# A change to a kernel

A Trainium2 kernel in Tile. Each change is traced through the code before it is run; then its result is given, and at the end why.

## The inputs

From the reference program:

~~~python
D_MODEL = 1024
BATCH = 1
SEQ = 1024
DEPTH = 1
CTX_LEN = 256
GRID_W = 64
N_HEADS = 16
N_KV_HEADS = 4
GROUP = N_HEADS // N_KV_HEADS
HEAD_DIM = D_MODEL // N_HEADS
ATTN_WIDTH = N_HEADS * HEAD_DIM
KV_WIDTH = N_KV_HEADS * HEAD_DIM
WINDOW = 128
Q_BLOCK = 128
ROPE_BASE = 10000.0
CONV_WIDTH = D_MODEL
CONV_SIZE = 3
N_EXPERTS = 16
EXPERT_FF = D_MODEL
CAPACITY_FACTOR = 2
N_MOD = 6
IN_WIDTH = ATTN_WIDTH + 2 * KV_WIDTH + 3 * CONV_WIDTH + 2 * D_MODEL
EPS = 1e-6
NEG_INF = -1e30
kernel_name = "hybrid_gated_swa_shortconv_ecmoe_dit"
_drawn_inputs = setup_inputs
def setup_inputs(seed: int = 0) -> dict:
    key = jax.random.key(seed)
    ks = jax.random.split(key, 20)
    f32 = jnp.float32
    def nrm(k, shape, scale):
        return jax.random.normal(k, shape, f32) * scale
    return {
        'x': nrm(ks[0], (BATCH, SEQ, D_MODEL), 1.0),
        'c': nrm(ks[1], (BATCH, D_MODEL), 1.0),
        'ctx': nrm(ks[2], (BATCH, CTX_LEN, D_MODEL), 1.0),
        'c_ctx': nrm(ks[3], (D_MODEL,), 1.0),
        'w_mod': nrm(ks[4], (DEPTH, D_MODEL, N_MOD * D_MODEL), 0.5 * D_MODEL ** -0.5),
        'b_mod': nrm(ks[5], (DEPTH, N_MOD * D_MODEL), 0.02),
        'norm1_g': 1.0 + nrm(ks[6], (DEPTH, D_MODEL), 0.02),
        'w_in': nrm(ks[7], (DEPTH, D_MODEL, IN_WIDTH), D_MODEL ** -0.5),
        'attn_sink': nrm(ks[8], (DEPTH, N_KV_HEADS, GROUP), 0.5),
        'conv_w': nrm(ks[9], (DEPTH, CONV_SIZE, CONV_WIDTH), CONV_SIZE ** -0.5),
        'w_proj_attn': nrm(ks[10], (DEPTH, ATTN_WIDTH, D_MODEL), ATTN_WIDTH ** -0.5),
        'w_proj_conv': nrm(ks[11], (DEPTH, CONV_WIDTH, D_MODEL), CONV_WIDTH ** -0.5),
        'w_out': nrm(ks[12], (DEPTH, D_MODEL, D_MODEL), D_MODEL ** -0.5),
        'norm2_g': 1.0 + nrm(ks[13], (DEPTH, D_MODEL), 0.02),
        'w_router': nrm(ks[14], (DEPTH, D_MODEL, N_EXPERTS), D_MODEL ** -0.5),
        'w_exp_gate': nrm(ks[15], (DEPTH, N_EXPERTS, D_MODEL, EXPERT_FF), D_MODEL ** -0.5),
        'w_exp_up': nrm(ks[16], (DEPTH, N_EXPERTS, D_MODEL, EXPERT_FF), D_MODEL ** -0.5),
        'w_exp_down': nrm(ks[17], (DEPTH, N_EXPERTS, EXPERT_FF, D_MODEL), EXPERT_FF ** -0.5),
        'final_norm_g': 1.0 + nrm(ks[18], (D_MODEL,), 0.02),
    }
def setup_inputs(seed=0):
    import zlib
    import numpy as np
    out = dict(_drawn_inputs(seed))
    spreads = {}
    factors = {'ctx': 15.206,
     'b_mod': 2.909,
     'norm1_g': 6.835,
     'attn_sink': 8.0,
     'norm2_g': 43.393,
     'final_norm_g': 8.52,
     'c_ctx': 4.507}
    for name, (base, spread) in spreads.items():
        noise = np.random.default_rng([zlib.crc32(name.encode()), seed]).standard_normal(out[name].shape)
        drawn = base * np.exp(spread * noise) if base else spread * noise
        out[name] = jnp.asarray(drawn.astype(out[name].dtype))
    for name, factor in factors.items():
        out[name] = (out[name] * factor).astype(out[name].dtype)
    return out
~~~

## The kernel

This version passes the check below. Parts that the changes do not touch are left out, as marked.

~~~python
from contextlib import ExitStack, nullcontext
import concourse.bass as bass
import concourse.tile as tile
from concourse import mybir
from concourse._compat import with_exitstack
from concourse.masks import make_identity
F32 = mybir.dt.float32
FR = mybir.dt.float32r
BF = mybir.dt.bfloat16
I32 = mybir.dt.int32
AF = mybir.ActivationFunctionType
OP = mybir.AluOpType
PSUM = bass.MemoryType.PSUM
DRAM = bass.MemoryType.DRAM
T, D, L = 1024, 1024, 256
NT, NK = T // 128, D // 128
# ... lines 17 to 22 left out
def hybrid_layer(ctx, tc, x, c, cx, c_ctx, w_mod, b_mod, norm1_g, w_in, attn_sink, conv_w,
                 w_pa, w_pc, w_out, norm2_g, w_router, w_g, w_u, w_d, final_g,
                 rope, masks, shifts, rconst, out):
    nc = tc.nc
    x, w_mod, w_in = x[0], w_mod[0], w_in[0]
# ... lines 28 to 30 left out
    def mm3(wh, wl, xs, first=True, last=True):
        for i, (o, xh, xl) in enumerate(xs):
            nc.tensor.matmul(o, lhsT=wh, rhs=xh, start=first, stop=False)
        for i, (o, xh, xl) in enumerate(xs):
            nc.tensor.matmul(o, lhsT=wh, rhs=xl, start=False, stop=False)
        for i, (o, xh, xl) in enumerate(xs):
            nc.tensor.matmul(o, lhsT=wl, rhs=xh, start=False, stop=last)
    consts = ctx.enter_context(tc.tile_pool(name="consts", bufs=1))
    ps = ctx.enter_context(tc.tile_pool(name="ps", bufs=1, space=PSUM))
    dram = ctx.enter_context(tc.tile_pool(name="dram", bufs=1, space=DRAM))
    wide = ExitStack()
    def new_wide():
        wide.close()
        return wide.enter_context(tc.tile_pool(name="wide", bufs=1, space=PSUM, side="right", reuse_waits="tile"))
# ... lines 45 to 47 left out
    def psT():
        return ps.tile([128, 512], F32, name="psT", bufs=2)
    banks = ExitStack()
    def new_banks():
        banks.close()
        return banks.enter_context(tc.tile_pool(name="banks", bufs=1, space=PSUM, reuse_waits="tile"))
# ... lines 54 to 63 left out
    rowd = dram.tile([4, D], F32, name="rowd")
    hd = dram.tile([T, D], F32, name="hd")
    md = dram.tile([T, D], F32, name="md")
# ... lines 67 to 72 left out
    stage_cm = tc.tile_pool(name="stage", bufs=1)
    stage = stage_cm.__enter__()
    hx_cm = tc.tile_pool(name="hx", bufs=1)
    hxp = hx_cm.__enter__()
    for kh, th in ((0, 0), (1, 1), (0, 1), (1, 0)):
        for hl in range(2):
            hxp.tile([128, 4, 512], F32, name=f"x{hl}{kh}{th}")
    X = {}
    xc_cm = tc.tile_pool(name="xc", bufs=1, side="right")
    xcp = xc_cm.__enter__()
# ... lines 83 to 85 left out
    def x_dma(t):
        if t < 4:
            if t % 2 == 0:
                xts[t] = hxp.tile([128, 2, D], F32, name=("x011", "x111")[t // 2])
                xts[t], xts[t + 1] = xts[t][:, 0], xts[t][:, 1]
        elif t < 6:
            xts[t] = qk.tile([128, D], F32, name=("v2", "t2")[t - 4])
        elif t < NT:
            if t == 6:
                xts[6] = xcp.tile([128, 2, D], F32, name="hcl")
                xts[6], xts[7] = xts[6][:, 0], xts[6][:, 1]
        else:
            xts[t] = xcp.tile([128, D], F32, name="xt", bufs=2)
# ... lines 99 to 101 left out
    def mod_load(n):
        jb, s = n // 2, 1 - n % 2
        pool, tag = ((qk, "wq3"), (qk, "wq2"), (qk, "q2"), (xcp, "hch"),
                     (xcp, "hcl"), (qk, "wq3"), (qk, "q2"), (xcp, "hch"))[n]
        wms[n] = pool.tile([128, NK, 256], F32, name=tag)
        src = w_mod[:, s * 1024 + jb * 256:s * 1024 + jb * 256 + 256].rearrange("(k p) f -> p k f", p=128)
        for part in ((slice(0, 4), slice(4, 8)) if n == 0 else (slice(0, 8),)):
            nc.sync.dma_start(out=wms[n][:, part], in_=src[:, part])
    crow = xcp.tile([16, 128], F32, name="crow")
    rows = stage.tile([48, 128], F32, name="gs", bufs=2)
    bm = b_mod.rearrange("o (j k p) -> (o j k) p", p=128, k=8)
# ... lines 113 to 122 left out
    identr = consts.tile([128, 128], FR, name="identr")
    nc.vector.tensor_copy(out=identr, in_=ident0)
    ident = identr.bitcast(F32)
    nhalf = consts.tile([128, 16], F32, name="nhalf")
# ... lines 127 to 132 left out
    prow = psT()
    nc.tensor.transpose(prow[:, 0:16], crow, ident[0:16, 0:16])
    sf = stage.tile([128, 2, NK], F32, name="sf")
    sil = xcp.tile([128, NK, 4], FR, name="sil")
    nc.scalar.activation(out=sf, in_=prow[:, 0:16].rearrange("p (j k) -> p j k", j=2), func=AF.Silu)
    nc.vector.tensor_copy(out=sil[:, :, 0:2], in_=sf.rearrange("p j k -> p k j"))
    nc.vector.tensor_tensor(out=sil[:, :, 2:4], in0=sf.rearrange("p j k -> p k j"), in1=sil[:, :, 0:2].bitcast(F32),
                            op=OP.subtract)
    for i in range(8):
        nc.tensor.matmul(pw[:, 0:512], lhsT=warm[:, 0:128], rhs=warm, start=True, stop=True)
    mA = stage.tile([128, NK, 2], F32, name="mA")
    mS = stage.tile([128, NK, 2], F32, name="mS")
    cols = stage.tile([128, 48], F32, name="cols")
    bsc1 = stage.tile([128, NK], F32, name="bsc1")
# ... lines 147 to 153 stand in the diff
        nc.sync.dma_start(out=rows[24:48], in_=conv_w.rearrange("o s (k p) -> (o s k) p", p=128))
        nc.sync.dma_start(out=sink, in_=bass.AP(tensor=attn_sink.tensor, offset=attn_sink.offset, ap=[[0, 128], [1, H]]))
        nc.sync.dma_start(out=jsh, in_=shifts)
        nc.sync.dma_start(out=ksh, in_=rconst[:, 408:416])
        prow = psT()
        nc.tensor.transpose(prow[:, 0:48], rows, ident[0:48, 0:48])
# ... lines 160 to 166 stand in the diff
        nc.vector.tensor_copy(out=cols[:, 0:24], in_=prow[:, 0:24])
        nc.vector.tensor_scalar(bsc1, cols[:, 8:16], 1.0, None, op0=OP.add)
    def raw_tile():
        return stage.tile([128, 1024], F32, name="raw", bufs=3)
    def split(src_ap, shape):
        raw = raw_tile()
        hi = stage.tile([128, 1024], FR, name="whi", bufs=2)
        lo = stage.tile([128, 1024], FR, name="wlo", bufs=2)
        nc.sync.dma_start(out=raw.rearrange("p (a b) -> p a b", a=shape), in_=src_ap)
        nc.scalar.copy(out=hi, in_=raw)
        nc.vector.tensor_tensor(out=lo, in0=raw, in1=hi.bitcast(F32), op=OP.subtract)
        return hi.rearrange("p (a b) -> p a b", a=shape), lo.rearrange("p (a b) -> p a b", a=shape)
    def colblock(w, c0):
        return split(w[:, c0:c0 + 128].rearrange("(k p) f -> p k f", p=128), 8)
    hch = xcp.tile([128, NK, L], FR, name="hch")
    hcl = xcp.tile([128, NK, L], FR, name="hcl")
# ... lines 183 to 189 left out
    def norm_sum(t):
        xn = xts[t]
        junk = psA() if t < 4 else qk.tile([128, D], F32, name="t1", bufs=2)
        nc.scalar.activation(out=junk, in_=xn, func=AF.Square, accum_out=ss[:, t:t + 1])
        nc.vector.tensor_scalar(ss[:, t:t + 1], ss[:, t:t + 1], 1.0 / D, EPS, op0=OP.mult, op1=OP.add)
        nc.gpsimd.tensor_tensor(out=rr[:, t:t + 1], in0=ss[:, t:t + 1], in1=nhalf[:, 0:1], op=OP.pow)
    def norm_mult(t):
        nc.vector.tensor_scalar(xts[t], xts[t], rr[:, t:t + 1], None, op0=OP.mult)
    mps, mws = {}, {}
    def mod_split(n, h):
        odd = n % 2
        wh = (xcp if odd else qk).tile([128, 4, 256], FR, name=("t1", "xt")[odd], bufs=2)
        wl = stage.tile([128, 4, 256], FR, name="wlo", bufs=2) if odd else qk.tile([128, 4, 256], FR, name=("kh", "kl")[h])
        raw = wms[n][:, h * 4:h * 4 + 4]
        nc.scalar.copy(out=wh, in_=raw)
        nc.vector.tensor_tensor(out=wl, in0=raw, in1=wh.bitcast(F32), op=OP.subtract)
# ... lines 206 to 215 left out
    def mod_take(jb):
        mr = xcp.tile([4, 512], F32, name="mr")
        nc.vector.tensor_copy(out=mr, in_=mps.pop(jb))
        return mr
    def mod_turn(jb, mr):
        pc = (psB, psF)[jb % 2]()[:, 0:16]
        for q in range(4):
            nc.tensor.transpose(pc[:, q * 4:q * 4 + 4], mr[:, q * 128:(q + 1) * 128], ident[0:4, 0:4])
        return pc
    def mod_cols(jb, pc):
        ms = xcp.tile([128, 2, 2, 2], F32, name="ms")
        nc.vector.tensor_reduce(out=ms.rearrange("p s m j -> p (s m) j"),
                                in_=pc.rearrange("p (a h j) -> p a j h", h=2, j=2), op=OP.add, axis=mybir.AxisListType.X)
        k2 = slice(jb * 2, jb * 2 + 2)
# ... lines 230 to 232 left out
        nc.vector.tensor_tensor(out=mA[:, k2], in0=mA[:, k2], in1=bc(cols[:, 16 + jb * 2:18 + jb * 2]), op=OP.mult)
        nc.vector.tensor_tensor(out=mS[:, k2], in0=ms[:, 0], in1=bc(cols[:, jb * 2:2 + jb * 2]), op=OP.add)
    def turn_cols(ts, k):
        pt = psT()
        for j, t in enumerate(ts):
            nc.tensor.transpose(pt[:, j * 128:(j + 1) * 128], xts[t][:, k * 128:(k + 1) * 128], ident)
        return pt[:, 0:len(ts) * 128]
    def modulate(pt, k, dh, dl, s):
        mt = qk.tile([128, 512], F32, name="ks", bufs=2)[:, 0:pt.shape[-1]]
        A, S = mA[:, k, s:s + 1], mS[:, k, s:s + 1]
        nc.scalar.activation(out=dh, in_=pt, func=AF.Identity, scale=A, bias=S)
        if k % 2:
            nc.scalar.activation(out=mt, in_=pt, func=AF.Identity, scale=A, bias=S)
        else:
            nc.vector.tensor_scalar(mt, pt, A, S, op0=OP.mult, op1=OP.add)
        nc.vector.tensor_tensor(out=dl, in0=mt, in1=dh.bitcast(F32), op=OP.subtract)
    def modulate_part(pt, k, hf):
        if k % 4 == 0:
            for hl in range(2):
                X[hl, k // 4, hf] = hxp.tile([128, 4, 512], FR, name=f"x{hl}{k // 4}{hf}")
        modulate(pt, k, X[0, k // 4, hf][:, k % 4], X[1, k // 4, hf][:, k % 4], 0)
# ... lines 254 to 260 left out
    def gate_half(blk, half, st):
# ... lines 262 to 264 left out
        pf = psB() if "alone" in st and half == 1 else psF()
        ts = slice(half * 512, half * 512 + 512)
        for k in range(NK):
            mm3(wh[:, k], wl[:, k], [(pf, X[0, k // 4, half][:, k % 4], X[1, k // 4, half][:, k % 4])],
                first=(k == 0), last=(k == NK - 1))
            if k < NK - 1:
                yield
        gs = stage.tile([128, 512], F32, name="gs", bufs=2)
        nc.scalar.copy(out=gs, in_=pf)
        nc.sync.dma_start(out=gd[blk // 8, blk % 8, :, ts], in_=gs)
        yield
    def filler():
        for n in range(2 * 2 * NK):
            yield from gate_half(n // 2, n % 2 ^ (n // 2 == 2 * NK - 1), gst)
    fill = filler()
    def pour(n):
        for _ in range(n):
            next(fill, None)
    def wpart_load(c0, k2):
        raw = raw_tile() if k2 < 3 else stage.tile([128, 1024], F32, name="whi", bufs=2)
        raw = raw.rearrange("p (a b) -> p a b", a=2)
        nc.sync.dma_start(out=raw, in_=w_in[k2 * 256:(k2 + 1) * 256, c0:c0 + 512].rearrange("(k p) f -> p k f", p=128))
        return raw
    def wgroup_load(c0):
        return [wpart_load(c0, k2) for k2 in range(NK // 2)]
    def wgroup_split(k2, raw):
        w = qk.tile([128, 2, 2, 512], FR, name=f"wq{k2}")
        nc.scalar.copy(out=w[:, 0], in_=raw)
        nc.vector.tensor_tensor(out=w[:, 1], in0=raw, in1=w[:, 0].bitcast(F32), op=OP.subtract)
# ... lines 294 to 306 left out
    def rope_pair(pv, nh, t0):
# ... lines 308 to 310 left out
        nc.vector.tensor_tensor(out=t1, in0=pv, in1=cosb[:, t0:t0 + 2, None, :].to_broadcast([128, 2, nh, HD]),
                                op=OP.mult)
        pr = pv.rearrange("p t h (a s f) -> p t h a s f", a=2, s=2)
        t2r = t2.rearrange("p t h (a s f) -> p t h a s f", a=2, s=2)
        for s in range(2):
            for t in range(2):
                nc.vector.tensor_tensor(out=t2r[:, t, :, :, s], in0=pr[:, t, :, :, 1 - s],
                                        in1=sinb[:, t0 + t, None, :, s].to_broadcast([128, nh, 2, 16]), op=OP.mult)
# ... lines 319 to 333 left out
    def kv_post(pa, ci, t0):
# ... lines 335 to 338 left out
        nc.scalar.copy(out=v2[:, :, :, 0], in_=pv)
        nc.vector.tensor_tensor(out=v2[:, :, :, 1], in0=pv, in1=v2[:, :, :, 0].bitcast(F32), op=OP.subtract)
# ... lines 341 to 343 left out
        if ci:
            kr = qk.tile([128, 2, 8, HD], F32, name="t1", bufs=2)[:, :, 0:G]
            nc.scalar.copy(out=kr, in_=pk)
# ... lines 347 to 350 left out
        for t in range(2):
            krb = kr[:, t, :, None, :].to_broadcast([128, G, 2, HD])
            nc.scalar.copy(out=kh[:, t], in_=krb)
            nc.vector.tensor_tensor(out=kl[:, t], in0=krb, in1=kh[:, t].bitcast(F32), op=OP.subtract)
        for t in range(2):
            for hl, kx in ((0, kh), (1, kl)):
                pt = psT().bitcast(FR)
# ... lines 358 to 360 left out
                eng = nc.vector.tensor_copy if hl else nc.scalar.copy
                eng(out=ks, in_=pt.bitcast(F32).rearrange("p (g b) -> p g b", g=G))
                nc.scalar.dma_start(out=kd[:, :, hl, (kc + t) * 128:(kc + t + 1) * 128].rearrange("g p f -> p g f"),
                                    in_=ks.bitcast(F32))
    def q_post(pa, qg, t0):
        qr = rope_pair(pa.rearrange("p t (h d) -> p t h d", h=8), 8, t0)
        q2 = qk.tile([128, 2, 8, 2, HD], FR, name="q2")
        nc.scalar.copy(out=q2[:, :, :, 0], in_=qr)
        nc.vector.tensor_tensor(out=q2[:, :, :, 1], in0=qr, in1=q2[:, :, :, 0].bitcast(F32), op=OP.subtract)
        for t in range(2):
            for gg in range(2):
                pt = psT().bitcast(FR)
                for h in range(4):
                    nc.tensor.transpose(pt[:, h * 128:(h + 1) * 128],
                                        q2[:, t, gg * 4 + h].rearrange("p a d -> p (a d)"), identr)
                qs = qk.tile([128, 512], FR, name="ks",bufs=2) if gg else qk.tile([128, 512], FR, name="qs", bufs=2)
# ... lines 377 to 416 stand in the diff
        for a in pairs:
            for t in range(2):
                nat_part(acc[a][:, t], wg, hx(0), hx(1), 2 * a + t, k)
    with tc.manual_schedule(engines={mybir.EngineType.PE, mybir.EngineType.DVE, mybir.EngineType.Activation}):
        for nh in ((0, 0), (0, 1), (1, 0), (1, 1)):
            mod_split(*nh)
# ... lines 423 to 434 left out
        for jb in range(4):
# ... lines 436 to 446 left out
            pc = mod_turn(jb, mr)
            mod_cols(jb, pc)
# ... lines 449 to 476 left out
        acc.append(acc_pair(one_tile()))
# ... lines 478 to 485 left out
    kv_post(acc[0], 0, 0)
    todo = [(KV0, hx(0), hx(1), 6, kv_post, 0), (KV0, hc(hch), hc(hcl), 0, kv_post, 1)]
# ... lines 488 to 491 left out
    lates = [lambda: kv_post(acc[1], 0, 2), lambda: kv_post(acc[2], 0, 4)]
    for n, (c0, ah, al, t0, post, arg) in enumerate(todo):
# ... lines 494 to 496 left out
        if n == 1:
            for k in range(NK):
                modulate(turn_cols((NT, NT + 1), k), k, hch[:, k], hcl[:, k], 1)
        if wc0 != c0:
            wg, wc0 = [], c0
            for k2, raw in enumerate(wgroup_load(c0)):
                wg += wgroup_split(k2, raw)
# ... lines 504 to 506 left out
        lates.pop(0)()
        if n == 0:
            gate_load(0)
            small_tables()
        if n == 2:
            psB, psF = two_tiles()
# ... lines 513 to 529 stand in the diff
    qk_cm.__exit__(None, None, None)
    xc_cm.__exit__(None, None, None)
    at_cm = tc.tile_pool(name="at", bufs=1, side="right", reuse_waits="tile")
    at = at_cm.__enter__()
    class Unit:
        def __init__(self, g, i):
            if i == 0:
                self.load_k(g)
            self.g, self.i = g, i
            self.js = [j for j in (i - 1, i, i + 1) if 0 <= j < NT]
            self.n = len(self.js) * 128
            self.chunks = self.js + [8, 9]
            self.k2t, self.v2t = kvt[g]
            self.q2 = at.tile([128, 512], FR, name="q2", bufs=4)
            (nc.sync if g or i > 1 else nc.gpsimd).dma_start(out=self.q2.bitcast(F32), in_=qd[g, i])
            if i == 0 and g > 0:
                self.load_v(g)
            self.l4 = at.tile([128, 4], F32, name="l4", bufs=4)
            self.nm4 = at.tile([128, 4], F32, name="nm4", bufs=4)
            self.pr = []
            self.th = {}
            self.po = None
# ... lines 552 to 556 left out
        def scores(self, h):
# ... lines 558 to 565 left out
            nc.vector.tensor_tensor_reduce(
                out=sn, in0=sp[:, 512 - n:768],
                in1=msk.rearrange("p a b -> p (a b)")[:, mo * 128:mo * 128 + n + L], op0=OP.add, op1=OP.min,
                scale=-0.125, scalar=nsink[:, g * 4 + h:g * 4 + h + 1], accum_out=self.nm4[:, h:h + 1])
            p = at.tile([128, 640], F32, name="p", bufs=12)[:, 0:n + L]
            nc.scalar.activation(out=p, in_=sn, func=AF.Exp, scale=-1.0, bias=self.nm4[:, h:h + 1],
                                 accum_out=self.l4[:, h:h + 1])
            self.pr.append(p)
        def normalise(self):
# ... lines 575 to 580 left out
            for h in range(4):
                nc.gpsimd.tensor_scalar(self.pr[h], self.pr[h], l4[:, h:h + 1], 1.0, op0=OP.mult, op1=OP.mult)
        def turn(self, ci):
            pt = psT()
            for h in range(4):
                nc.tensor.transpose(pt[:, h * 128:(h + 1) * 128], self.pr[h][:, ci * 128:(ci + 1) * 128], ident)
            th = at.tile([128, 512], FR, name="th", bufs=3)
            tl = at.tile([128, 512], FR, name="tl", bufs=3)
            nc.scalar.copy(out=th, in_=pt)
            nc.vector.tensor_tensor(out=tl, in0=pt, in1=th.bitcast(F32), op=OP.subtract)
            self.th[ci] = (th, tl)
        def values(self, ci):
            if ci == 0:
                self.po = psB()
            th, tl = self.th.pop(ci)
            last = len(self.chunks) - 1
            nc.tensor.matmul(self.po, lhsT=self.v2t[:, self.chunks[ci]], rhs=th, start=(ci == 0), stop=False)
            nc.tensor.matmul(self.po, lhsT=self.v2t[:, self.chunks[ci]], rhs=tl, start=False, stop=(ci == last))
            if ci == last:
# ... lines 600 to 602 left out
                nc.scalar.copy(out=ot, in_=po[64:128])
# ... lines 604 to 606 left out
    def x_sums(ks):
        def part(hl, kh, th):
            return X[hl, kh, th].bitcast(F32)[:, ks]
        add, sub = ((lambda o, a, b, op=op: nc.gpsimd.tensor_tensor(out=o, in0=a, in1=b, op=op)) for op in (OP.add, OP.subtract))
        r = [raw_tile(), raw_tile()]
        t1, t2, t3, t4 = r[0][:, 0:512], r[0][:, 512:1024], r[1][:, 0:512], r[1][:, 512:1024]
        sub(t1, part(0, 0, 1), part(0, 0, 0))
        sub(t2, part(1, 0, 1), part(1, 0, 0))
        add(t1, t1, t2)
        sub(t3, part(0, 1, 1), part(0, 0, 1))
        sub(t4, part(1, 1, 1), part(1, 0, 1))
        add(t3, t3, t4)
        sub(t2, part(0, 1, 1), t1)
        add(t2, t2, part(1, 1, 1))
        sub(t4, part(0, 1, 0), t2)
        add(t4, t4, part(1, 1, 0))
        for n in range(2):
            hi = stage.tile([128, 2, 512], FR, name="whi", bufs=2)
            lo = stage.tile([128, 2, 512], FR, name="wlo", bufs=2)
            rv = r[n].rearrange("p (a b) -> p a b", a=2)
            nc.scalar.copy(out=hi, in_=rv)
            nc.vector.tensor_tensor(out=lo, in0=rv, in1=hi.bitcast(F32), op=OP.subtract)
            for hl, v in ((0, hi), (1, lo)):
                nc.sync.dma_start(out=xd[n * 2:n * 2 + 2, hl, :, ks].rearrange("n p f -> p n f"), in_=v.bitcast(F32))
    def sums_of(eng, which, ks, p11, p12, p21, p22):
        for o_, a, b in ((p11, p12, p11), (p12, p22, p12), (p22, p22, p11), (p21, p21, p22)):
            eng.tensor_tensor(out=o_, in0=a, in1=b, op=OP.subtract)
    def sums_out(which, ks, p11, p12, p21, p22):
        for n, p in enumerate((p11, p12, p22, p21)):
            nc.sync.dma_start(out=sums[which][n, ks], in_=p)
    def o_rows(ks, p1, p2):
        nc.sync.dma_start(out=p1, in_=od[ks * 128:(ks + 1) * 128])
        for th in range(2):
            nc.sync.dma_start(out=p2[th], in_=od[512 + ks * 128:512 + (ks + 1) * 128, th * 512:th * 512 + 512])
# ... lines 641 to 646 stand in the diff
    msk = at.tile([128, 9, 128], F32, name="msk")
    nc.gpsimd.dma_start(out=msk, in_=masks)
    units.append(Unit(*order[1]))
    units[0].load_v(0)
    for u in units:
        for h in range(4):
# ... lines 653 to 656 left out
    for n in range(len(order)):
        cur = units.pop(0)
        nxt = Unit(*order[n + 2]) if n + 2 < len(order) else None
        units.append(nxt)
        nch = len(cur.chunks)
# ... lines 662 to 668 stand in the diff
        for s in range(nch + 1):
            if s < nch:
                cur.turn(s)
            if nxt and s < 4:
                nxt.scores(s)
# ... lines 674 to 679 stand in the diff
    os_cm.__exit__(None, None, None)
    mp_cm = tc.tile_pool(name="mp", bufs=1, side="right", reuse_waits="tile")
    mp = mp_cm.__enter__()
    def mp_slot(i):
        return mp.tile([128, 1024], F32, name=f"mp{i}")
    tx_cm = tc.tile_pool(name="tx", bufs=1, side="right", reuse_waits="tile")
# ... lines 686 to 697 left out
    def spread_row(dst, src):
        nc.sync.dma_start(out=dst[0:1], in_=src)
        for hf in range(2):
            hs = slice(hf * 512, hf * 512 + 512)
            pt = psT()
            nc.tensor.matmul(pt, lhsT=ones[0:1].to_broadcast([1, 128]), rhs=dst[0:1, hs], start=True, stop=True)
            nc.scalar.copy(out=dst[:, hs], in_=pt)
    def bcast_row(dst, src):
        nc.sync.dma_start(out=dst, in_=bass.AP(tensor=src.tensor, offset=src.offset, ap=[[0, 128], [1, 1024]]))
    h0, h1 = slice(0, 512), slice(512, 1024)
# ... lines 708 to 720 left out
    k0, k1 = slice(0, 4), slice(4, 8)
    def split2(src, hi, lo):
        nc.scalar.copy(out=hi, in_=src)
        tt(out=lo, in0=src, in1=hi.bitcast(F32), op=OP.subtract)
        return hi, lo
    def split_big(src):
        return split2(src, *[stage.tile([128, 8, 128], FR, name=nm, bufs=2) for nm in ("whi", "wlo")])
    class Pair:
        def __init__(self, n):
            self.n, self.m, self.kind = (n, n // 3, n % 3) if n < 12 else (n, n % 4, n // 4)
            w, c0 = cols3[n]
            self.r = [raw_tile().rearrange("p (a b) -> p a b", a=8) for i in range(2)]
            for i in (1, 0):
                nc.sync.dma_start(out=self.r[i], in_=w[:, c0 + i * 512:c0 + i * 512 + 128].rearrange("(k p) f -> p k f", p=128))
        def sums13(self):
            r0, r1 = self.r
            self.sa = raw_tile().rearrange("p (a b) -> p a b", a=8)
            tt(out=self.sa[:, k0], in0=r1[:, k0], in1=r1[:, k1], op=OP.add)
            tt(out=self.sa[:, k1], in0=r0[:, k0], in1=r1[:, k0], op=OP.subtract)
# ... lines 740 to 743 left out
        def sums24(self):
            r0, r1 = self.r
            tt(out=r1[:, k0], in0=self.sa[:, k0], in1=r0[:, k0], op=OP.subtract)
            tt(out=r1[:, k1], in0=r0[:, k1], in1=r1[:, k0], op=OP.subtract)
# ... lines 748 to 751 left out
        def banks(self):
            self.b = [psT(), psT(), psB(), psF()] if self.n % 2 else [psa.tile([128, 512], F32, name=f"w{c}") for c in range(4)]
# ... lines 754 to 758 left out
        def quad(self, q):
            b = self.b
            i, hs, p, u = ((0, h1, b[0], self.u2), (1, h0, b[1], self.u2), (1, h1, self.p57, self.u2), (0, h0, b[3], None))[q]
            if self.kind == 0:
                if q == 0:
                    st["cs"] = [mp_slot(0), mp_slot(1)]
                o_ = st["cs"][i][:, hs]
                if u is None:
                    nc.scalar.copy(out=o_, in_=p)
# ... lines 768 to 770 left out
            if self.kind < 3:
                o_ = st["cs" if self.kind == 1 else "y"][i][:, hs]
            else:
                o_ = mps[self.m + 4 * i][:, hs]
            if u is not None:
# ... lines 776 to 781 left out
                if self.kind < 4 and self.n >= 10:
                    nc.gpsimd.tensor_tensor(out=o_, in0=p, in1=o_, op=OP.mult)
                    self.y_out(q)
                    return
            if self.kind == 4:
                v = p if u is not None else self.v[q % 2] if self.n == NP - 1 else tmp()
                tt(out=v, in0=p, in1=self.sig[q], op=OP.mult)
                tt(out=o_, in0=o_, in1=v, op=OP.add)
                return
            tt(out=o_, in0=p, in1=o_, op=OP.mult)
# ... lines 792 to 798 left out
        def conv(self, i, part):
            if part == 0:
# ... lines 801 to 803 left out
            z, o_, cw = st["cs"][i], st["y"][i], self.cw
            if part == 0:
                nc.scalar.activation(out=o_, in_=z, func=AF.Copy, scale=cw[1])
                nc.vector.scalar_tensor_tensor(out=o_[:, 1:], in0=z[:, :-1], scalar=cw[0], in1=o_[:, 1:], op0=OP.mult, op1=OP.add)
            else:
                nc.vector.scalar_tensor_tensor(out=o_[:, :-1], in0=z[:, 1:], scalar=cw[2], in1=o_[:, :-1], op0=OP.mult, op1=OP.add)
# ... lines 810 to 821 left out
    def o_late(ks):
        st["o"] = o_rows(ks, mp_slot(7), [stage.tile([128, 512], F32, name="gs", bufs=2) for th in range(2)])
    takes = (("t1", (tx, "t1")), ("t3", (tx, "t3")), ("b11", (0, 0)), ("b22", (1, 1)), ("t4", (tx, "t4")), ("t2", (tx, "t2")), ("b21", (1, 0)))
    opsets = [{nm: X[nm] for nm in ("t1", "t2", "t3", "t4")}, {}, {}]
    for kh, th in ((0, 0), (1, 0), (1, 1)):
        opsets[0][f"b{kh + 1}{th + 1}"] = [X[hl, kh, th] for hl in range(2)]
    def op_load(which, j):
        nm, at_ = takes[j]
        if nm[0] == "t":
            hi, lo = (tx.tile([128, 4, 512], FR, name=f"{nm}{hl}") for hl in range(2))
            src = sums[which][("t1", "t3", "t2", "t4").index(nm)].rearrange("k p f -> p k f")
        else:
            kh, th = at_
            hi, lo = (hxp.tile([128, 4, 512], FR, name=f"x{hl}{kh}{th}") for hl in range(2))
# ... lines 836 to 842 left out
    def op_split(which, j):
        hi, lo = opsets[which + 1][takes[j][0]]
# ... lines 845 to 847 left out
        for eng, ks in parts:
# ... lines 849 to 995 left out
        nc.scalar.copy(out=woh[k], in_=wo_raw[j])
# ... lines 997 to 1051 left out
    def out_proj(t, js, pa, cs=halves):
# ... lines 1053 to 1064 left out
    def residual(x1t, pa, cs=slice(0, 1024)):
# ... lines 1066 to 1078 left out
    def turn_x1(x1t, k0, kn):
# ... lines 1080 to 1082 left out
        eng = nc.scalar.copy if k0 % 8 == 0 else nc.vector.tensor_copy
        xT = stage.tile([128, 4, 128], F32, name="gs", bufs=2)
        eng(out=xT[:, 0:kn], in_=pt.rearrange("p (a b) -> p a b", a=kn))
        return [xT[:, j] for j in range(kn)]
    def turn_split(x1t):
        lo = stage.tile([128, NK, 128], FR, name="wlo", bufs=2)
        xT = []
        for kk in (slice(0, 4), slice(4, 8)):
# ... lines 1091 to 1095 left out
            hi = stage.tile([128, 4, 128], FR, name="gs", bufs=2)
# ... lines 1097 to 1106 left out
        nc.scalar.copy(out=lT, in_=pl)
# ... lines 1108 to 1133 left out
        nc.scalar.copy(out=tru[:, ts], in_=pair[:, ts].bitcast(BF).rearrange("p (n a) -> p n a", a=2)[:, :, 1])
    def router_row():
# ... lines 1136 to 1140 left out
        nc.vector.tensor_tensor(out=wr, in0=wr, in1=rtc[:, 1, :, None].to_broadcast([128, NK, E]), op=OP.mult)
        nc.scalar.copy(out=wrg[:, :, 0], in_=wr)
        nc.vector.tensor_tensor(out=wrg[:, :, 1], in0=wr, in1=wrg[:, :, 0].bitcast(F32), op=OP.subtract)
        return bc
    def router_spread(bc):
        pl = psT()
# ... lines 1147 to 1162 left out
    for t in range(NT - 1):
# ... lines 1164 to 1169 left out
        with nullcontext() if t < 2 else tc.manual_schedule(engines={mybir.EngineType.PE, mybir.EngineType.DVE, mybir.EngineType.Activation}):
# ... lines 1171 to 1193 left out
            square(t, xs[t], pa, slice(0, 1024), ss2[:, t:t + 1])
# ... lines 1195 to 1197 left out
    parts = (slice(0, 512), slice(512, 896), slice(896, 1024))
    ssp = ro.tile([128, 3], F32, name="ssp")
    psa = new_wide()
    pas = [psa.tile([128, 512 if n < 2 else 1024], F32, name=f"part{n}")[:, 0:parts[n].stop - parts[n].start] for n in (2, 0, 1)]
    pas = pas[1:] + pas[:1]
    def part(n, js):
        ts = slice((t % 2) * 128, (t % 2) * 128 + 128)
        for j in js:
            k = KO[j]
            for a, ws in ((mh, (woh, wol)), (ml, (woh,))):
                for w in ws:
                    nc.tensor.matmul(pas[n], lhsT=a[t // 2][k // 4][:, k % 4, ts], rhs=w[k][:, parts[n]],
                                     start=(j == 0 and a is mh and w is woh), stop=(j == NK - 1 and a is ml))
    def residual_part(n):
        cs, pa = parts[n], pas[n]
        nc.vector.tensor_tensor(out=pa, in0=pa, in1=g1r[:, cs], op=OP.mult)
        nc.vector.tensor_tensor(out=x1t[:, cs], in0=x1t[:, cs], in1=pa, op=OP.add)
# ... lines 1215 to 1217 left out
    with tc.manual_schedule(engines={mybir.EngineType.PE, mybir.EngineType.DVE, mybir.EngineType.Activation}):
        part(0, range(0, 5))
        repeat(t - 2)
        xT = turn_split(xs[t - 1])
        part(0, range(5, NK))
        residual_part(0)
        part(1, range(2))
        lT = logits(xT)
        part(1, range(2, 4))
# ... lines 1227 to 1229 left out
        part(1, range(4, NK))
# ... lines 1231 to 1233 left out
        part(2, range(3))
        pl = psT()[:, 0:E]
# ... lines 1236 to 1239 left out
        part(2, range(3, 6))
        xT += turn_x1(x1t, 4, 7 - 4)
        nc.vector.tensor_tensor(out=sst, in0=ssp[:, 0:1], in1=ssp[:, 1:2], op=OP.add)
        nc.vector.tensor_scalar(sst, sst, 1.0 / D, EPS, op0=OP.mult, op1=OP.add)
        part(2, range(6, NK))
# ... lines 1245 to 1248 left out
        nc.vector.scalar_tensor_tensor(out=sst, in0=ssp[:, 2:3], scalar=1.0 / D, in1=sst, op0=OP.mult, op1=OP.add)
# ... lines 1250 to 1254 left out
    hx2 = raw_tile()
    nc.scalar.activation(out=hx2, in_=x1t, func=AF.Copy, scale=r2[:, t:t + 1])
    nc.gpsimd.tensor_tensor(out=hx2, in0=hx2, in1=g2nr, op=OP.mult)
# ... lines 1258 to 1264 left out
        mo.tile(shape, FR, name=nm)
# ... lines 1266 to 1276 left out
    def load_unit(eng):
# ... lines 1278 to 1280 left out
        raw = pool.tile([128, 1024], F32, name=nm)
        (w, e), k = mats[n // NK], n % NK
        eng.dma_start(out=raw, in_=w[e][k * 128:k * 128 + 128])
        loaded.append(raw)
    split_no = [0]
    def wunit():
        if not loaded:
            load_unit(nc.sync)
        raw = loaded.pop(0)
        split_no[0] += 1
# ... lines 1291 to 1300 stand in the diff
        if rd == 0:
            nc.vector.tensor_scalar(over, cnt8[:, NT - 1:NT], cnt7, float(CAP), op0=OP.add, op1=OP.is_ge)
        else:
            cnt = ro.tile([128, 1], F32, name="cnt", bufs=2)
            nc.vector.tensor_scalar(rsc, tru if rd < 4 else pair, cand.bitcast(F32), None, op0=OP.is_ge, op1=OP.add,
                                    accum_out=cnt)
            nc.vector.tensor_scalar(over, cnt, float(CAP), None, op0=OP.is_ge)
        pj = psT()[:, 0:1]
        nc.tensor.matmul(pj, lhsT=blkb, rhs=over, start=True, stop=True)
        step_ = float(1 << (27 - 3 * rd))
        cand = ro.tile([128, 1], I32, name="cand", bufs=2)
        if rd < 7:
            nc.vector.scalar_tensor_tensor(out=cand, in0=pj, scalar=step_, in1=base, op0=OP.mult, op1=OP.add)
            nxt = ro.tile([128, 1], F32 if rd < 6 else I32, name="pre", bufs=2)
            nc.vector.scalar_tensor_tensor(out=nxt, in0=pj, scalar=step_, in1=over_base, op0=OP.mult, op1=OP.add)
# ... lines 1316 to 1322 stand in the diff
            inc = ro.tile([128, 1], I32, name="inc", bufs=2)
            nc.vector.tensor_scalar(inc, pj, -1.0, step_, op0=OP.add, op1=OP.mult)
            if rd < 9:
                nc.vector.tensor_tensor(out=cand, in0=inc, in1=trial, op=OP.bitwise_or)
            nc.vector.tensor_tensor(out=pre, in0=pre, in1=inc, op=OP.bitwise_or)
        if 6 <= rd < 8:
            trial = ro.tile([128, 1], I32, name="trial", bufs=2)
            nc.vector.tensor_tensor(out=trial, in0=pre, in1=jsh[:, rd + 2:rd + 3], op=OP.bitwise_or)
    tb = ro.tile([128, 128], F32, name="rep", bufs=2)
    nc.vector.tensor_copy(out=tb, in_=pre.bitcast(F32).to_broadcast([128, 128]))
    pt = psT()
# ... lines 1334 to 1341 left out
    def places(es):
# ... lines 1343 to 1346 left out
        ptot = psT()[:, 0:n]
        for t in range(NT):
            nc.tensor.matmul(ptot, lhsT=onesb, rhs=ge[:, 0, t, es], start=(t == 0), stop=(t == NT - 1))
        pcu = psT()
        pvg, pve = (pcu[:, a * 128:a * 128 + NT * n].rearrange("p (t e) -> p t e", t=NT) for a in range(2))
        for a, pv in enumerate((pvg, pve)):
# ... lines 1353 to 1355 left out
        nc.vector.tensor_scalar(need[:, es], ptot, -1.0, float(CAP), op0=OP.mult, op1=OP.add)
# ... lines 1357 to 1361 left out
        nc.vector.tensor_tensor(out=s_, in0=s_, in1=ge[:, 1, :, es], op=OP.mult)
        nc.vector.tensor_tensor(out=s_, in0=s_, in1=ge[:, 0, :, es], op=OP.add)
        nc.vector.tensor_tensor(out=posm[:, :, es], in0=p_, in1=s_, op=OP.mult)
    places(slice(0, 1))
    rem = ro.tile([128, NT, E], F32, name="rep", bufs=2)
    nc.vector.tensor_copy(out=aux[:, :, :, 2], in_=aff)
    nc.vector.tensor_tensor(out=rem, in0=aff, in1=aux[:, :, :, 2], op=OP.subtract)
    nc.vector.tensor_copy(out=aux[:, :, :, 3], in_=rem)
    nc.vector.tensor_tensor(out=rem, in0=rem, in1=aux[:, :, :, 3], op=OP.subtract)
# ... lines 1371 to 1373 left out
    def one_hot(e):
        oneh = ro.tile([128, NT, 128], BF, name="rsc") if e == 0 else (m2 if e < 4 else mo).tile([128, NT, 128], BF, name="ye" if e < 4 else "part", bufs=1 if e < 4 else 8)
# ... lines 1376 to 1378 left out
    def pick(es):
        pi = psT()
        for n, e in enumerate(es):
# ... lines 1382 to 1395 left out
        if e0:
            nc.vector.scalar_tensor_tensor(out=idxs[:, e0:e0 + n], in0=sb[:, :, 1], scalar=128.0, in1=sb[:, :, 0],
                                           op0=OP.mult, op1=OP.add)
        nc.vector.tensor_tensor(out=sb[:, :, 3], in0=sb[:, :, 3], in1=sb[:, :, 4], op=OP.add)
        nc.vector.tensor_tensor(out=gates[:, e0:e0 + n], in0=sb[:, :, 2], in1=sb[:, :, 3], op=OP.add)
    def transpose_split(src, n):
        h_ = mo.tile([128, NK, 128], FR, name=n + "h", bufs=1)
        l_ = mo.tile([128, NK, 128], FR, name=n + "l", bufs=1)
        for kk in range(2):
            pt = psT()
# ... lines 1406 to 1408 left out
            ks = slice(kk * 4, kk * 4 + 4)
            ptv = pt.rearrange("p (a b) -> p a b", a=4)
            nc.scalar.copy(out=h_[:, ks], in_=ptv)
            nc.vector.tensor_tensor(out=l_[:, ks], in0=ptv, in1=h_[:, ks].bitcast(F32), op=OP.subtract)
        return h_, l_
    def mm_nat(outs, ah, al):
        for k in range(NK):
            hi, lo = ahead.pop(0) if ahead else wunit()
            terms = [(ah, hi), (ah, lo), (al, hi)]
# ... lines 1418 to 1430 left out
    def gate_up(e, mid):
# ... lines 1432 to 1438 left out
        nc.vector.scalar_tensor_tensor(out=hh, in0=pu, scalar=gates[:, e:e + 1], in1=hh, op0=OP.mult, op1=OP.mult)
        return hh, r
    def down(e, th, tl):
        p0_, p1_ = psB(), psF()
        mm_nat([p0_, p1_], th, tl)
        ye = m2.tile([128, 1024], F32, name="ye")
        for s, p in ((0, p0_), (1, p1_)):
            hs = slice(s * 512, s * 512 + 512)
            nc.vector.tensor_tensor(out=ye[:, hs], in0=p, in1=g2r[:, hs], op=OP.mult)
# ... lines 1448 to 1458 left out
    places(slice(1, E))
# ... lines 1460 to 1490 left out
            identb = mo.tile([128, 128], BF, name="part", bufs=8)
# ... lines 1492 to 1506 left out
    yt = [mo.tile([128, 1024], FR, name="part", bufs=8) for _ in range(2)]
    for s in range(2):
        hs = slice(s * 512, s * 512 + 512)
        nc.scalar.copy(out=yt[0][:, hs], in_=ye[:, hs])
        nc.vector.tensor_tensor(out=yt[1][:, hs], in0=ye[:, hs], in1=yt[0][:, hs].bitcast(F32), op=OP.subtract)
    pair = one_tile()
    for t in range(NT):
# ... lines 1514 to 1522 left out
        o_ = mo.tile([128, 1024], F32, name="part", bufs=8)
        xt = pa
        if not by_pe:
            nc.vector.tensor_tensor(out=x2[t], in0=pa, in1=x2[t], op=OP.add)
            xt = x2[t]
# ... lines 1528 to 1544 left out
def _tables():
    import numpy as np
    row = np.repeat(np.arange(T // 64, dtype=np.float32), 64)
# ... lines 1548 to 1557 left out
    lo = np.where(k >= q, 0, big).astype(np.float32)
    hi = np.where(k <= q, 0, big).astype(np.float32)
# ... lines 1560 to 1594 left out
~~~

## The check

Each version is built for the chip and then run in the instruction-level simulator with its race detector on. The run must end, and the outputs must be finite and agree with the reference within bounds. A version can fail by a data race, a semaphore race, a deadlock, NaN or inf, wrong values, a read of memory that it has not written, or a refusal by the build. The simulator fills memory that was never written with NaN and refuses most reads of bytes that still belong to an earlier tile. Tile gives a tile its slot at its first write; tiles of one tag take their slots in the order in which the code first writes them, while other ready work may be reordered; a deadlock over slots is found when the kernel is built. The race detector takes semaphore waits and drains, with what follows from them, as order. Queue order serves between TensorE's matmuls and transposes, except in the row-tile case below; on another engine it does not order a compute instruction's write after an earlier compute instruction's read, whatever the distance. It also counts as data races, when nothing orders them, two engines on one PSUM bank and 32-partition quadrant, reads included; two matmuls from different row tiles of one tiling mode into one bank and quadrant; and two Pool instructions in which different Q7 cores both read or both write the same 16 partitions, the cores being counted from each operand's start partition. A wait on an engine's compute instruction covers its earlier compute instructions. Most reads of SBUF or PSUM bytes last written under another tensor's name are refused, padding included.

## Change 1, to the kernel above

~~~diff
--- before.py
+++ after.py
@@ -147,7 +147,7 @@
     sink = stage.tile([128, H], F32, name="sink")
     nsink = stage.tile([128, H], F32, name="nsink")
     ones = consts.tile([128, 1], F32, name="ones")
-    onesr = consts.tile([128, 2], FR, name="onesr")[:, 0:1]
+    onehot = consts.tile([128, 4], FR, name="onehot")
     jsh = mc.tile([128, 10], I32, name="jsh")
     ksh = mc.tile([128, 8], F32, name="ksh")
     def small_tables():
@@ -160,7 +160,8 @@
         nc.vector.tensor_copy(out=cols[:, 24:48], in_=prow[:, 24:48])
         nc.vector.tensor_scalar(nsink, sink, -1.0, None, op0=OP.mult)
         nc.vector.memset(ones, 1.0)
-        nc.vector.tensor_copy(out=onesr, in_=ones)
+        for i in range(3):
+            nc.vector.tensor_scalar(onehot[:, i:i + 1], ones, float(i == 1), None, op0=OP.mult)
     def first_cols():
         prow = psT()
         nc.tensor.transpose(prow[:, 0:24], rows[0:24], ident[0:24, 0:24])
@@ -377,40 +378,6 @@
                 eng = nc.vector.tensor_copy if gg else nc.scalar.copy
                 eng(out=qs, in_=pt.bitcast(F32))
                 nc.scalar.dma_start(out=qd[qg * 2 + gg, t0 + t], in_=qs.bitcast(F32))
-    accs = []
-    class Row:
-        def __init__(self, n):
-            self.n, self.part, self.w = n, n + 2, {}
-            if n == 0:
-                accs[:] = [xcp.tile([128, 2, D], F32, name="hch")]
-            self.acc = accs[0][:, n % 2]
-        def load(self, k):
-            self.w[k] = xcp.tile([128, D], F32, name="xt", bufs=2) if k else self.acc
-            nc.sync.dma_start(out=self.w[k], in_=w_mod[k * 128:(k + 1) * 128, self.part * 1024:self.part * 1024 + 1024])
-        def add(self, k):
-            w = self.w[k]
-            nc.scalar.activation(out=w, in_=w, func=AF.Copy, scale=sf[:, 0, k:k + 1])
-            if k:
-                nc.gpsimd.tensor_tensor(out=self.acc, in0=w, in1=self.acc, op=OP.add)
-        def total(self):
-            both = xcp.tile([128, 2, D], FR, name="hcl")
-            hi, lo = both[:, 0], both[:, 1]
-            nc.scalar.copy(out=hi, in_=self.acc)
-            nc.gpsimd.tensor_tensor(out=lo, in0=self.acc, in1=hi.bitcast(F32), op=OP.subtract)
-            for hf in range(2):
-                cs = slice(hf * 512, hf * 512 + 512)
-                pc = slice(self.part * 1024 + hf * 512, self.part * 1024 + hf * 512 + 512)
-                br = xcp.tile([1, 512], F32, name="br")
-                nc.gpsimd.dma_start(out=br, in_=b_mod[:, pc])
-                pf = psT()[0:1]
-                for i, x_ in enumerate((hi, lo)):
-                    nc.tensor.matmul(pf, lhsT=onesr, rhs=x_[:, cs], start=(i == 0), stop=(i == 1))
-                nc.vector.tensor_tensor(out=br, in0=pf, in1=br, op=OP.add)
-                if self.part == 4:
-                    nr = xcp.tile([1, 512], F32, name="nr")
-                    nc.gpsimd.dma_start(out=nr, in_=norm2_g[:, cs])
-                    nc.vector.scalar_tensor_tensor(out=br, in0=br, scalar=1.0, in1=nr, op0=OP.add, op1=OP.mult)
-                nc.gpsimd.dma_start(out=rowd[self.n:self.n + 1, cs], in_=br)
     wg = []
     acc = [acc_pair(psA()), acc_pair(psA())]
     def step(k, pairs):
@@ -513,17 +480,6 @@
         if t0 == NT - 2 and arg == 1 and c0 == 512:
             pour(8)
         lates.append(lambda p=post, pa=pa, a=arg, t=t0: p(pa, a, t))
-        if n >= 2:
-            if n % 2 == 0:
-                row = Row(n // 2 - 1)
-                row.load(0)
-                row.load(1)
-            for k in range(n % 2 * 4, n % 2 * 4 + 4):
-                if 1 < k + 1 < NK:
-                    row.load(k + 1)
-                row.add(k)
-            if n % 2:
-                row.total()
     late = lates.pop()
     late()
     pour(16)
@@ -641,6 +597,46 @@
         return 0, ks, p1[:, 0:512], p1[:, 512:1024], *p2
     os_cm = tc.tile_pool(name="os", bufs=1)
     osp = os_cm.__enter__()
+    def mod_row(n):
+        part = n + 2
+        acc = osp.tile([128, 1024], F32, name=("o1", "o2")[n % 2])
+        def load(k):
+            w = raw_tile()
+            nc.sync.dma_start(out=w, in_=w_mod[k * 128:(k + 1) * 128, part * 1024:part * 1024 + 1024])
+            return w
+        w = load(0)
+        yield
+        for k in range(NK):
+            nc.gpsimd.tensor_scalar(w if k else acc, w, sf[:, 0, k:k + 1], 1.0, op0=OP.mult, op1=OP.mult)
+            if k:
+                nc.gpsimd.tensor_tensor(out=acc, in0=w, in1=acc, op=OP.add)
+            if k < NK - 1:
+                w = load(k + 1)
+                yield
+        small = raw_tile()
+        br, nr = small[0:2, 0:512], small[0:2, 512:1024]
+        nc.sync.dma_start(out=br, in_=b_mod[:, part * 1024:part * 1024 + 1024].rearrange("o (h f) -> (o h) f", h=2))
+        if part == 4:
+            nc.sync.dma_start(out=nr, in_=norm2_g.rearrange("o (h f) -> (o h) f", h=2))
+        hi = stage.tile([128, 1024], FR, name="raw", bufs=3)
+        lo = osp.tile([128, 1024], FR, name=("o1", "o2")[1 - n % 2])
+        nc.scalar.copy(out=hi, in_=acc)
+        nc.gpsimd.tensor_tensor(out=lo, in0=acc, in1=hi.bitcast(F32), op=OP.subtract)
+        yield
+        pf = psT()[0:2]
+        for hf in range(2):
+            cs = slice(hf * 512, hf * 512 + 512)
+            for v in (hi, lo):
+                nc.tensor.matmul(pf, lhsT=onehot[:, 1 - hf:3 - hf], rhs=v[:, cs], start=(hf == 0 and v is hi), stop=(hf == 1 and v is lo))
+        nc.vector.tensor_tensor(out=br, in0=pf, in1=br, op=OP.add)
+        if part == 4:
+            nc.vector.scalar_tensor_tensor(out=br, in0=br, scalar=1.0, in1=nr, op0=OP.add, op1=OP.mult)
+        yield
+        nc.sync.dma_start(out=rowd[n].rearrange("(h f) -> h f", h=2), in_=br)
+    def mod_rows():
+        for n in range(4):
+            yield from mod_row(n)
+    mod_steps = mod_rows()
     kvt = {}
     order = [(g, i) for g in range(G) for i in range(NT)]
     units = [Unit(*order[0])]
@@ -662,7 +658,8 @@
         if n in (4, 10, 16, 22):
             x_sums((n - 4) // 6)
         if n in (25, 29):
-            o = o_rows((n - 25) // 4, osp.tile([128, 1024], F32, name="o1"), [osp.tile([128, 512], F32, name=f"o2{th}") for th in range(2)])
+            o1, o2 = (osp.tile([128, 2, 512], F32, name=f"o{a}") for a in (1, 2))
+            o = o_rows((n - 25) // 4, o1.rearrange("p a b -> p (a b)"), [o2[:, 0], o2[:, 1]])
         if n in (27, 31):
             sums_of(nc.gpsimd, *o)
             sums_out(*o)
@@ -674,6 +671,8 @@
                 if s == 3:
                     nxt.normalise()
             pour(1)
+            if s in (1, 4) and n not in (4, 10, 16, 22):
+                next(mod_steps, None)
             if s > 0:
                 cur.values(s - 1)
     at_cm.__exit__(None, None, None)
@@ -1291,10 +1290,10 @@
         hi = mo.tile([128, 1024], FR, name="part", bufs=8)
         lo = mo.tile([128, 1024], FR, name="part", bufs=8)
         nc.scalar.copy(out=hi, in_=raw)
-        eng = nc.gpsimd if split_no[0] <= 4 else nc.vector
+        eng = nc.gpsimd if split_no[0] <= 3 else nc.vector
         eng.tensor_tensor(out=lo, in0=raw, in1=hi.bitcast(F32), op=OP.subtract)
         return hi, lo
-    ahead = [wunit() for k in range(4)]
+    ahead = [wunit() for k in range(3)]
     base, over_base = ksh[:, 0:1], ksh[:, 1:2]
     for rd in range(10):
         over = ro.tile([128, 1], BF, name="over", bufs=2)
@@ -1316,7 +1315,7 @@
             if rd < 6:
                 base = nxt
                 over_base = ro.tile([128, 1], F32, name="obase", bufs=2)
-                nc.vector.tensor_tensor(out=over_base, in0=base, in1=ksh[:, rd + 2:rd + 3], op=OP.add)
+                nc.vector.tensor_scalar(over_base, base, ksh[:, rd + 2:rd + 3], None, op0=OP.add)
             else:
                 pre = nxt
         else:
~~~

### Trace

1. Hunks in order.
 - `onesr` [128,2] becomes `onehot` [128,4] FR in `consts`.
 - `small_tables` writes three columns of `onehot`.
 - Class `Row` and its calls in the `todo` loop go, with their `hch`, `hcl`, `xt`, `br` and `nr` tiles in `xcp`.
 - Generator `mod_row` is added: `raw` (bufs=3), osp `o1`/`o2`, one `psT` bank, writes to `rowd[n]`.
 - At n = 25 and 29, `o1` is [128,2,512] and a single `o2` replaces `o20`/`o21`.
 - The unit loop gains `next(mod_steps, None)` at s in (1, 4).
 - `ahead` drops from 4 to 3, and the Pool split threshold from 4 to 3.
 - `over_base` is made by `tensor_scalar` with a pointer scalar.

2. `onehot`. For i = 0, 1, 2, `float(i == 1)` gives 0, 1, 0. Column 3 is never written. Is it read? `onehot[:, 1 - hf:3 - hf]` is columns 1:3 = (1,0) for hf=0 and 0:2 = (0,1) for hf=1. Column 3 is untouched by reads. `ones` is memset just before, and `small_tables()` runs at n == 0 of `todo`, well before the units. The DVE output is FR, as the matmul operand needs, and the 4-byte start offset is element aligned.

3. PSUM group. `pf = psT()[0:2]`, 512 fp32, one bank. The four matmuls are hf0/hi with start, hf0/lo, hf1/hi, and hf1/lo with stop. `v is hi` is an identity test on the very objects in the tuple, so only the first starts and only the last stops. Could row 1 be lost? The start matmul writes row 1 with zeros, sets its bits, and hf=1 adds the second half there. Row 0 then gets zeros added. Only one `first_mm` falls in this bank, so the zero-region rule in the Trainium skill's PSUM page is kept. Both rows come out as full sums. K is 128 throughout, so no second row tile arises.

4. Arithmetic per row. k=0: Pool writes `acc` = w·sf[:,0,0]. k=1..7: Pool scales w in place, then adds it to `acc`. The old code scaled on ScalarE and added on Pool, giving the same sum. `tensor_scalar` with scalars (pointer, 1.0), mult/mult is the form `normalise` uses, with all operands in SBUF. Every operand starts at partition 0, so each Q7 core keeps its own 16 partitions. Dependent Pool instructions get semaphores from the framework. `sf` is in `stage`, written by the Silu, and `stage` is evidently still open, since `x_sums` draws raw tiles from it.

5. Small operands. `b_mod[:, part*1024 ...]` is [1,1024], rearranged to [2,512]. `br` is partitions 0:2, columns 0:512 of a raw tile, and `nr` is columns 512:1024. Is `nr` read unwritten? Its read and its DMA are both under `part == 4`, which is n = 2. `tensor_tensor` on DVE takes one PSUM input and one SBUF input at partition 0. `rowd[n].rearrange("(h f) -> h f", h=2)` puts row 0 in columns 0:512 and row 1 in 512:1024, matching `cs`. The parts are 2..5 for rows 0..3, as in `n + 2` before.

6. Step count. Yields per row: one after `load(0)`, seven for k=0..6, one after `lo`, one after the add: 10. Four rows give 40, and a 41st `next` issues row 3's DMA. `nch` is 4 at the ends and 5 inside, so `range(nch + 1)` always holds s=4: two calls per unit. Units 0..23 minus {4,10,16,22} are 20 units, 40 calls. Call 41 falls at n=24, s=1. At n=25 `o1` and `o2` are taken for `o_rows`. Row 3's `acc` (o2) and `lo` (o1) have had their last accessors traced by then.

7. osp slots. Row 0: acc o1, lo o2. Row 1: acc o2, lo o1. Does row 1's acc wait on something later? It needs `lo` of row 0 released, whose last reader is row 0's matmul, earlier in the code. Row 1's lo needs row 0's acc released, last read by `lo`'s subtract and `hi`'s copy, also earlier. Rows 2 and 3 repeat this. Bytes: before 4096 + 2·2048 = 8192 per partition, now 4096 + 4096 = 8192, so no growth.

8. Raw slots, three of them; can `x_sums` deadlock? It needs two at once. Before n=4, 8 calls have run: k=6 is done and the tile for k=7 is held. Before n=10: 18 calls, row 1's eighth state. Before n=16 and n=22: 28 and 38, the same state. So one slot is held by `w` and two remain. `x_sums` tiles are released by a ScalarE copy and a DVE subtract, needing `whi`/`wlo` slots, which gate matmuls free; none of these needs `w`. A gate's raw tile following them can take a slot from `r[0]` or `r[1]`.

9. Raw at the row end. At the ninth call `w` for k=7 is used, then `small` and `hi` are taken: three at most, with `w` released by Pool's add. `hi`'s first write needs `acc`, which depends on Pool work traced earlier and no later raw tile. `small` and `hi` free once the `psT` matmuls, the add and the DMA have run; these do not need a later raw tile either. At the next row `load(0)` takes the third slot or one just freed. Gate raws come between, but are consumed by `split`'s copy and subtract. How the left-out `gate_load` holds its tiles is not visible; `split` itself reads raw at once. No cycle shows.

10. `psT`, two slots. The `pf` tile is first written and drained by DVE inside one generator step. `turn` writes its `pt` and drains it in its own call. The matmul waits on `lo` from Pool, traced one step earlier, and that Pool work does not need a later `psT`. Closed.

11. Removed block. `hch` and `hcl` in `xcp` lose later users only. The printed readers of `onesr` were all in `Row`. The `rowd` writes now end at n=24; no printed read of `rowd` lies before the unit loop ends, and lines 686 to 697 and 708 to 720 are left out. The framework follows DRAM tile writes.

12. `o_rows` passes `o1` flattened to [128,1024] and `o2[:, 0]`, `o2[:, 1]` as [128,512]; `p1[:, 0:512]` still slices 2-D. `sums_out` at 27 precedes the new tiles at 29. The shapes close.

13. `ahead` with three units holds 6 of 8 `part` slots rather than 8. `mm_nat` falls back to `wunit()` for the fourth, in unit order, as `loaded` is a FIFO. Where other `load_unit` calls sit is left out. The threshold 3 keeps all ahead units' subtracts on Pool.

14. `over_base`: `base` is F32 for rd < 6, and `ksh[:, rd + 2:rd + 3]` reaches column 7 of 8. A pointer scalar add in fp32 gives the same value as the tensor add. Both start at partition 0.

15. Weighing. No fault was found. The riskiest new access is the raw tile held by `mod_row` across `x_sums`; `if s in (1, 4) and n not in (4, 10, 16, 22)` fixes the state there to one held slot. The next riskiest is the reuse of `o1`/`o2` at n=25, closed by 41 calls ending at n=24. What remains is unseen: `gate_load` and the later weight loads. The forecast is a pass.

Verdict before the run: it passes the check (chance of passing: 86 in 100).

### Result

The version passed the check. It also gave the right result on a Trainium2 chip.

## Why change 1 passed

A near version was refused by the build:

~~~text
ValueError: I-2430: Engine Pool is invalid for TensorScalarPtr instruction. Must be DVE. A scalar_tensor_tensor runs only on the Vector engine (DVE), and the compiler refuses the program. Use nc.vector.scalar_tensor_tensor
  line 1590, in kernel: hybrid_layer(tc, *args)
  line 675, in hybrid_layer: next(mod_steps, None)
  line 639, in mod_rows: yield from mod_row(n)
  line 611, in mod_row: nc.gpsimd.scalar_tensor_tensor(out=acc, in0=w, scalar=sf[:, 0, k:k + 1], in1=acc, op0=OP.mult, op1=OP.add)
~~~

From that version to this one:

~~~diff
--- before.py
+++ after.py
@@ -608,8 +608,7 @@
         yield
         for k in range(NK):
+            nc.gpsimd.tensor_scalar(w if k else acc, w, sf[:, 0, k:k + 1], 1.0, op0=OP.mult, op1=OP.mult)
             if k:
-                nc.gpsimd.scalar_tensor_tensor(out=acc, in0=w, scalar=sf[:, 0, k:k + 1], in1=acc, op0=OP.mult, op1=OP.add)
-            else:
-                nc.gpsimd.tensor_scalar(acc, w, sf[:, 0, 0:1], 1.0, op0=OP.mult, op1=OP.mult)
+                nc.gpsimd.tensor_tensor(out=acc, in0=w, in1=acc, op=OP.add)
             if k < NK - 1:
                 w = load(k + 1)
@@ -660,5 +659,6 @@
             x_sums((n - 4) // 6)
         if n in (25, 29):
-            o = o_rows((n - 25) // 4, osp.tile([128, 1024], F32, name="o1"), [osp.tile([128, 512], F32, name=f"o2{th}") for th in range(2)])
+            o1, o2 = (osp.tile([128, 2, 512], F32, name=f"o{a}") for a in (1, 2))
+            o = o_rows((n - 25) // 4, o1.rearrange("p a b -> p (a b)"), [o2[:, 0], o2[:, 1]])
         if n in (27, 31):
             sums_of(nc.gpsimd, *o)
~~~

The easiest place to break was the multiply-accumulate that `mod_row` puts on Pool. For each k the row needs `acc` plus w times `sf[:, 0, k:k + 1]`. This version does it in two instructions: `nc.gpsimd.tensor_scalar(w if k else acc, w, sf[:, 0, k:k + 1], 1.0, ...)`, then for k > 0 `nc.gpsimd.tensor_tensor(out=acc, in0=w, in1=acc, op=OP.add)`. The first form already stands in `normalise`. The second, a Pool add of two SBUF tiles, stood in the removed `Row.add`.

The near version fused both into `nc.gpsimd.scalar_tensor_tensor(out=acc, in0=w, scalar=sf[:, 0, k:k + 1], in1=acc, ...)`. The build stopped on that line: "Engine Pool is invalid for TensorScalarPtr instruction. Must be DVE". That branch is first taken at k = 1. The `tensor_scalar` with a pointer scalar at k = 0 had been issued before it and was not the line refused.

The deciding rule, that `scalar_tensor_tensor` runs only on the Vector engine, comes from the message. The `scalar_tensor_tensor` that `mod_row` keeps, on `br`, is on `nc.vector`.

The rest holds by count: `mod_rows` needs 41 calls, and 40 fall in units 0 to 23, so the last lands at n = 24, before `o_rows` takes `o1` and `o2` at n = 25.

The trace in hindsight. The forecast was right. Step 4 decided it: it checked the Pool pair `tensor_scalar` and `tensor_tensor`, though it closed the first only by likeness to `normalise`. Recounted: 10 yields per row, 8, 18, 28 and 38 calls before the four `x_sums`, 8192 bytes before and after in `osp`, column 7 of `ksh`.

Steps 8 and 9 rested on the unseen `gate_load`, step 11 on left-out readers of `rowd`, step 13 on unseen `load_unit` calls. The pass settles, for the build and the simulator, the slot doubts of steps 8 and 9 and the read order of step 11. The right result on the chip agrees. Step 15 ranked the raw slots as the main risk and did not name the operation choice on Pool.

To carry over. When elementwise work moves to Pool, check that each operation is accepted on that engine: here a pointer-scalar `tensor_scalar` followed by `tensor_tensor` builds, while the fused `scalar_tensor_tensor` is refused.
